# A change to a kernel

A Trainium2 kernel in raw Bass for eight cores. Each change is traced through the code before it is run; then its result is given, and at the end why.

## The inputs

From the reference program:

~~~python
D_MODEL = 1024
BATCH = 1
SEQ = 16384
DEPTH = 1
DEC_BATCH = 2
DEC_SEQ = 8192
PAST_LEN = 128
N_GROUPS = 3
WINDOWS = (128, 512, 2048)
DILATIONS = (1, 4, 16)
HEADS_PER_GROUP = 8
HEAD_DIM = 64
ATTN_WIDTH = HEADS_PER_GROUP * HEAD_DIM
QKV_WIDTH = N_GROUPS * ATTN_WIDTH
CONV_WIDTH = 512
CONV_K = 3
N_BRANCH = 2
IN_WIDTH = 3 * QKV_WIDTH + ATTN_WIDTH + 4 * CONV_WIDTH + N_BRANCH * D_MODEL
RMS_EPS = 1e-6
NEG_BIG = -1e30
kernel_name = "hybrid_dilated_attn_shortconv_encoder"
def setup_inputs(seed: int = 0) -> dict:
    key = jax.random.key(seed)
    ks = jax.random.split(key, 10)
    f32 = jnp.float32
    x_prompt = jax.random.normal(ks[0], (BATCH, SEQ, D_MODEL), f32)
    x_sample = jax.random.normal(ks[1], (DEC_BATCH, DEC_SEQ, D_MODEL), f32)
    norm_g = 1.0 + 0.02 * jax.random.normal(ks[2], (DEPTH, D_MODEL), f32)
    w_in = jax.random.normal(ks[3], (DEPTH, D_MODEL, IN_WIDTH), f32) * D_MODEL ** -0.5
    b_gate = 0.01 * jax.random.normal(ks[4], (DEPTH, N_BRANCH * D_MODEL), f32)
    conv_w = jax.random.normal(ks[5], (DEPTH, CONV_K, CONV_WIDTH), f32) * CONV_K ** -0.5
    w_attn_out = jax.random.normal(ks[6], (DEPTH, ATTN_WIDTH, D_MODEL), f32) * ATTN_WIDTH ** -0.5
    w_conv_out = jax.random.normal(ks[7], (DEPTH, CONV_WIDTH, D_MODEL), f32) * CONV_WIDTH ** -0.5
    w_o = jax.random.normal(ks[8], (DEPTH, D_MODEL, D_MODEL), f32) * D_MODEL ** -0.5
    final_g = 1.0 + 0.02 * jax.random.normal(ks[9], (D_MODEL,), f32)
    return {"x_prompt": x_prompt, "x_sample": x_sample, "norm_g": norm_g, "w_in": w_in,
            "b_gate": b_gate, "conv_w": conv_w, "w_attn_out": w_attn_out,
            "w_conv_out": w_conv_out, "w_o": w_o, "final_g": final_g}
~~~

## The kernel

This version passes the check below. Parts that the changes do not touch are left out, as marked.

~~~python
import contextlib
import heapq
import numpy as np
import ml_dtypes
import concourse.bass as bass
import concourse.mybir as mybir
from concourse.bass_utils import run_bass_kernel_spmd
F32 = mybir.dt.float32
BF16 = mybir.dt.bfloat16
AF = mybir.ActivationFunctionType
ALU = mybir.AluOpType
NCORES = 8
D = 1024
INW = 9216
TOK_CORE = 4096
NHALF = 2
NOWN = 2048
WIN = 4096
XROWS = 6144
EPS = 1e-6
DIL = (1, 4, 16)
VB_T = 192
C_Q, C_K, C_V, C_ZA, C_HC, C_GB, C_GC, C_ZB, C_G = 0, 1536, 3072, 4608, 5120, 5632, 6144, 6656, 7168
CF_HB, CF_CW, CF_FL, CF_BG, CF_MH, CF_EPS = 0, 16, 28, 32, 48, 49
R16 = [4 * (p % 4) + p // 4 for p in range(16)]
SLOT = ({0: 0, 1: 1, 2: 2, 3: 3}, {2: 2, 3: 3, 4: 0, 5: 1})
def _slopes():
    n = 24
    s = 2.0 ** (-8.0 * np.arange(1, n + 1) / n)
    return s.astype(np.float32).reshape(3, 8)
def _tile_off(g):
    idx = np.arange(128)
    if g == 0:
        return 16 * (4 * (idx // 64) + idx % 4) + np.array(R16)[idx % 64 // 4]
    if g == 1:
        return 4 * (16 * (idx // 64) + idx % 16) + idx % 64 // 16
    return idx
def _etab():
    sl = _slopes()
    out = np.zeros((24, 128, 256), np.float32)
    for g in range(3):
        off = _tile_off(g).astype(np.int64)
        for t, base in enumerate((-64, 64)):
            delta = (off[:, None] + base) - off[None, :]
            ad = np.abs(delta)
# ... lines 46 to 51 left out
def _patterns():
    p = np.zeros((128, 6, 64), np.float32)
    for g in range(3):
        lower = _tile_off(g) < 64
        p[:, g, :] = lower[:, None]
        p[:, 3 + g, :] = (~lower)[:, None]
    return p.astype(ml_dtypes.bfloat16).reshape(128, 6 * 64)
class Ref:
    __slots__ = ("a", "cells", "n")
    def __init__(self, a, cells, n):
        self.a = a
        self.cells = cells
        self.n = n
class Buf:
    def __init__(self, space, cell, byte0, ap2d, isz):
        self.space, self.cell, self.byte0, self.isz = space, cell, byte0, isz
        self.t, self.off, self.ps = ap2d.tensor, ap2d.offset, ap2d.ap[0][0]
        self.w = ap2d.ap[1][1]
        self.memo = {}
# ... lines 71 to 87 left out
    def cols(self, c0, n, p0=0, npart=128):
        return self.ap(c0, [[1, n]], p0, npart)
# ... lines 90 to 92 left out
LAT = {"pe": 0.25, "act": 0.12, "dve": 0.12, "pool": 0.6}
class Recorder:
    def __init__(self):
        self.ops = []
        self.lastw = {}
        self.readers = {}
        self.tag = ""
# ... lines 100 to 143 left out
        def offer(o):
            for n in o.engs:
                cand[n].append(o)
# ... lines 147 to 242 left out
def build_program():
    nc = bass.Bass("TRN2", target_bir_lowering=False)
    R = Recorder()
    xw = nc.dram_tensor("xw", [XROWS, D], F32, kind="ExternalInput")
    wblk = nc.dram_tensor("wblk", [88 * 128, 1024], F32, kind="ExternalInput")
    gvec = nc.dram_tensor("gvec", [D], F32, kind="ExternalInput")
    fgvec = nc.dram_tensor("fgvec", [D], F32, kind="ExternalInput")
    cfp_d = nc.dram_tensor("cfp", [128, 32], F32, kind="ExternalInput")
    cbf_d = nc.dram_tensor("cbf", [128, 512], BF16, kind="ExternalInput")
    et_d = nc.dram_tensor("etab", [4 * 128, 1536], BF16, kind="ExternalInput")
    y_d = nc.dram_tensor("y", [TOK_CORE, D], F32, kind="ExternalOutput")
    ck_d = nc.dram_tensor("ck", [12 * 128, 2048], BF16)
    cv_d = nc.dram_tensor("cv", [12 * 128, 16 * VB_T], BF16)
    NSP, NPOOL = 48, 24
    with contextlib.ExitStack() as es:
        def sb(name, shape, dt):
            return es.enter_context(nc.sbuf_tensor(name, shape, dt))
        YB = 119 * 1024
        hnT_t = sb("hnT", [128, 8 * WIN], BF16)
# ... lines 262 to 270 left out
        ps_t = es.enter_context(nc.psum_tensor("ps", [128, 4096], F32))
        sem = {n: es.enter_context(nc.semaphore("s_" + n)) for n in ("pe", "act", "dve", "pool", "rt")}
        for i in range(NSP):
            sem["d_sp%d" % i] = es.enter_context(nc.semaphore("d_sp%d" % i))
        for i in range(NPOOL):
            sem["d_pool%d" % i] = es.enter_context(nc.semaphore("d_pool%d" % i))
        hnT = Buf("hnT", 128, 0, hnT_t[:], 2)
# ... lines 278 to 286 left out
        def yb(kb, nbytes, dt):
            lo = int(kb * 1024)
            assert lo % 32 == 0 and lo + nbytes <= YB, (kb, nbytes)
            a = Y_t[:, lo // 2:(lo + nbytes) // 2]
            if dt == F32:
                a = a.bitcast(F32)
            return Buf("Y", 128, lo, a, 4 if dt == F32 else 2)
# ... lines 294 to 334 left out
        def c_act(n):
            return 0.17 + n * 0.00084
        def c_dve(n):
            return 0.16 + n * 0.00107
        def c_dve2(n):
            return 0.15 + n * 0.00053
        def act(out, in_, func, scale=1.0, bias=None, accum=None):
            kw = {}
            rd, wr = [in_], [out]
            if bias is not None:
                kw["bias"] = bias.a
                rd.append(bias)
            if accum is not None:
                kw["accum_out"] = accum.a
                wr.append(accum)
            R.add("act", [lambda e: e.activation(out=out.a, in_=in_.a, func=func, scale=scale, **kw)],
                  c_act(in_.n) + (0.2 if accum is not None else 0), rd, wr)
        def tt(out, a, b, op, fast=False, eng="dve"):
            R.add(eng, [lambda e: e.tensor_tensor(out=out.a, in0=a.a, in1=b.a, op=op)],
                  c_dve2(out.n) if fast else c_dve(out.n), [a, b], [out])
        def stt(out, a, scalar, b, op0, op1, eng="dve"):
            rd = [a, b]
            sc = scalar
            if isinstance(scalar, Ref):
                rd.append(scalar)
                sc = scalar.a
            R.add(eng, [lambda e: e.scalar_tensor_tensor(out=out.a, in0=a.a, scalar=sc, in1=b.a, op0=op0, op1=op1)],
                  c_dve(out.n), rd, [out])
        def ts(eng, out, a, s1, s2, op0, op1=None, cost=None):
            rd = [a]
            sc1 = s1
            if isinstance(s1, Ref):
                rd.append(s1)
                sc1 = s1.a
            kw = {"op1": op1} if op1 is not None else {}
            R.add(eng, [lambda e: e.tensor_scalar(out=out.a, in0=a.a, scalar1=sc1, scalar2=s2, op0=op0, **kw)],
                  cost if cost is not None else c_dve(out.n), rd, [out])
        def copy(out, in_, engs=("act", "dve"), dcost=None):
            if isinstance(engs, str):
                engs = (engs,)
            costs = tuple(c_act(in_.n) if n == "act" else (dcost or c_dve(in_.n)) for n in engs)
            o = R.add(engs, None, costs, [in_], [out])
            def fn(e):
                if o.eng == "act":
                    return e.activation(out=out.a, in_=in_.a, func=AF.Copy)
                return e.tensor_copy(out=out.a, in_=in_.a)
            o.fns = [fn]
        def mm_cost(n, k):
            return max(n, 64) / 2400.0 + 0.0023
        def pe(mms, writes):
            rd = {}
            for m in mms:
                rd[id(m[1])] = m[1]
                rd[id(m[2])] = m[2]
            fns = [(lambda e, m=m: e.matmul(m[0].a, lhsT=m[1].a, rhs=m[2].a, start=m[3], stop=m[4])) for m in mms]
            R.add("pe", fns, sum(mm_cost(m[2].n, m[5]) for m in mms), list(rd.values()), writes)
# ... lines 391 to 399 left out
                def giving(e, fn=fns[give]):
                    fence["n"] += 1
                    return fn(e).then_inc(sem["rt"], 1)
                def taking(e, fn=fns[take]):
                    return fn(e)._wait_ge(sem["rt"], fence["n"])
# ... lines 405 to 407 left out
        def transposes(pairs, writes):
            rd = {id(i): i for _, i in pairs}
            fns = [(lambda e, o=o, i=i: e.transpose(out=o.a, in_=i.a, identity=ident.a)) for o, i in pairs]
            R.add("pe", fns, 0.0575 * len(pairs), list(rd.values()) + [ident], writes)
        def dma(q, out, in_, reads, writes, us, kind="d"):
            return R.add(q, [lambda e: e.dma_start(out=out, in_=in_)], 0.45 if q == "sp" else 0.6, reads, writes, (kind, us))
        def dma_tr(out, in_, us):
            R.add("sp", [lambda e: e.dma_start_transpose(out=out.a, in_=in_.a)], 1.3, [in_], [out], ("t", us))
        def dram_ref(name, i):
            return Ref(None, frozenset([(name, i)]), 0)
# ... lines 418 to 430 left out
        def own0(h):
            return 64 + 128 * h
        def own_rhs(h, kt, c):
            b = kt * WIN + 1024 * c
            if h == 0:
                return hnT.ap(b + 64, [[256, 4], [1, 128]])
            return hnT.ap(b + 192, [[256, 4], [-192, 2], [1, 64]])
        UNITS = [(0, 0), (0, 1), (0, 2)] + [(hp, g) for hp in (1, 2, 3) for g in (2, 1, 0)]
        FIRST_CONV = (1, 0)
        def unit_group(h, u):
            return 24 * h + u + (h == 0 and u > 0)
        def conv_group(h, ct):
            return 1 if (h, ct) == (0, 0) else 24 * h + 12 + ct
        seq = [None] * 48
        for h in range(NHALF):
            for u, (hp, g) in enumerate(UNITS):
                grp = [c + g * 512 + hp * 128 for c in (C_Q, C_K, C_V)]
                if u % 3 == 1 and hp > 0:
# ... lines 449 to 457 left out
        PLACE = {2: (1, 0, 3)}
        def wload(k, js=range(4), after=(), behind=None):
            if k >= len(seq):
                return
            assert wst["i"] - 1 <= k <= wst["i"]
            wst["i"] = k + 1
            for j in js:
                if j >= len(seq[k]):
                    continue
                col = seq[k][j]
                s = wslot(k, j)
                src = bass.AP(wblk, (col // 128) * 128 * 1024, [[1024, 128], [1, 1024]])
                o = wbf.cols(s * 1024, 1024)
                d = dma("pool", o.a, src, list(after), [o], 1.7)
                if behind is not None:
                    d.deps.add(behind.i)
        def wslot(k, j):
            assert wst["i"] > k
            return 4 * (k % 2) + PLACE.get(k, range(4))[j]
        def w_lhsT(s, kt):
            return wbf.cols(s * 1024 + kt * 128, 128)
        ring = {"r": tuple(range(8)), "i": 0, "at": dict.fromkeys(range(8), 0)}
        def use_bank(b):
            ring["i"] += 1
            ring["at"][b] = ring["i"]
            return b
        def next_bank(among=None):
            return use_bank(min(among or ring["r"], key=lambda b: (ring["at"][b], b)))
        def proj(bk, s, parts):
            mms = []
            for rhs, out in parts:
                for kt in range(8):
                    mms.append((out, w_lhsT(s, kt), rhs(kt), kt == 0, kt == 7, 128))
            pe(mms, [bankv[bk].cols(0, 512)])
        def proj_own(bk, s, h, c, by_block=False):
            if by_block:
                for j in range(4):
                    proj(bk, s, [(lambda kt: hnT.cols(kt * WIN + (4 * c + j) * 256 + 64, 128),
                                  bankv[bk].cols(128 * j, 128))])
                return
            proj(bk, s, [(lambda kt: own_rhs(h, kt, c), bankv[bk].cols(0, 512))])
        R_stat = {"i": 0}
        def stat_pair(np_=128):
            c0 = 2 * (R_stat["i"] % 16)
            R_stat["i"] += 1
            return stat.cols(c0, 1, 0, np_), stat.cols(c0 + 1, 1, 0, np_)
        def root(ms, rs, np_=128):
            mh = cf.cols(CF_MH, 1, 0, np_)
            R.add("pool", [lambda e: e.tensor_tensor(out=rs.a, in0=ms.a, in1=mh.a, op=ALU.pow)], 0.65, [ms, mh], [rs])
            return rs
        def rms_stat(src, junk, np_=128):
            ms, rs = stat_pair(np_)
            act(junk, src, AF.Square, scale=1.0 / 32, accum=ms)
            ts("pool", ms, ms, EPS, None, ALU.add, cost=0.25)
            return root(ms, rs, np_)
        lnc = {}
        def oldest(bufs):
            b = min(bufs, key=lambda b: lnc.get(b, 0))
            lnc[b] = 1 + max(lnc.values(), default=0)
            return b
        def ln_tile(loads, dsts, xts, xns, gb, junk, bank, after=(), kind="late"):
            xt, xn = oldest(xts), oldest(xns)
            x_all, n_all = xt.cols(0, 1024), xn.cols(0, 1024)
            parts = [dram_ref("part%d" % xt.byte0, k) for k in range(len(loads))]
            for k, (row0, dims, p0, np_) in enumerate(loads):
                o = xt.cols(0, 1024, p0, np_)
                d = dma("sp", o.a, bass.AP(xw, row0 * D, [[st * D, n] for st, n in dims] + [[1, D]]), list(after),
# ... lines 525 to 531 left out
            if kind == "d" and bank is None:
                for half, (b, eng) in enumerate(((2, "dve"), (3, "dve"))):
                    c0 = 512 * half
                    pb = bankb[b]
# ... lines 536 to 550 left out
        def load_vec(v, buf):
            o = buf.cols(0, 1024)
            dma("sp", o.a, bass.AP(v, 0, [[0, 128], [1, D]]), [], [o], 1.7)
        def ln_own(p, bank):
            return ln_tile([(16 * 64 + R16[p], [(16, 128)], 0, 128)], [(p * 256 + 64, [[1, 128]], 0, [[1, 128]])],
                    xt0e, xn0, gb0, jk0, bank, kind="d")
        def ln_span(c, i0s, n, bank):
            loads = [(16 * i0 + c, [(16, n), (4, 4)], 4 * n * k, 4 * n) for k, i0 in enumerate(i0s)]
            dsts = [(1024 * c + i0, [[256, 4], [1, n]], 4 * n * k, [[1, 4], [4, n]]) for k, i0 in enumerate(i0s)]
            ln_tile(loads, dsts, xt0, xn0, gb0, jk0, bank)
        def ln_beside():
# ... lines 562 to 574 left out
        def ln_h1(seg, pp, after):
            p = 2 * pp
            to = [(hnT, (p + j) * 256 + SLOT[1][4] * 64, WIN) if seg == 4 else (segV, 64 * (p + j), 1024) for j in range(2)]
            ln_tile([(1024 * seg + R16[p], [(16, 64)], 0, 64), (1024 * seg + R16[p + 1], [(16, 64)], 64, 64)],
                    [to[j] + (64 * j, 64) for j in range(2)], xt1, xn1, gb1, jk1, None, after)
        def seg_in(c):
            copy(hnT.ap(1024 * c + SLOT[1][5] * 64, [[WIN, 8], [256, 4], [1, 64]]),
                 segV.ap(256 * c, [[1024, 8], [64, 4], [1, 64]]), "dve", dcost=1.4)
        NFIRST = (1, 4, 16)
        NKT = (17, 20, 32)
        def tile_dims(g, first, isz):
            if g == 0:
                return 0 if first else 16, [[isz, 1]]
            if g == 1:
                return 0 if first else 4, [[5 * isz, 4]]
            return 0 if first else 16, [[isz, 16]]
# ... lines 591 to 604 left out
        def pieces(h, g, hp, par, k, by_block=(), vt=vtV):
# ... lines 606 to 610 left out
            def setup():
                nf = NFIRST[g]
                ones = {0: [[VB_T // 2, 17 - h]], 1: [[5 * VB_T // 2, 4], [VB_T // 2, 5 - h]],
                        2: [[VB_T // 2, 32 - 16 * h]]}[g]
                t0 = {0: h, 1: h, 2: 16 * h}[g]
                o = vbF[par].ap(t0 * VB_T // 2 + 32, ones + [[1, 32]])
                R.add("pool", [lambda e: e.memset(o.a, 1.0019378662109375)], 0.3 + 0.001 * o.n, [], [o])
                m0, mdims = tile_dims(g, h == 0, VB_T)
                copy(vb_b.ap(m0 * VB_T + 64, mdims + [[1, 64]]), patt.ap((g if h == 0 else 3 + g) * 64, [[0, nf], [1, 64]]),
                     "dve", dcost=0.2 + 0.00027 * 64 * nf)
                if h == 1:
                    carry(1, g, hp, par)
            def piece(s, parts, evac):
                def f():
                    bk = next_bank()
                    proj(bk, s, parts(bankv[bk]))
                    copy(*evac(bankv[bk]))
                return f
            def own(s, c, dst, src):
                def f():
                    bk = next_bank()
                    proj_own(bk, s, h, c, c in by_block)
                    copy(dst, bankv[bk].ap(*src))
                return f
            def tr(t0s, cols):
                def f():
                    bk = next_bank()
                    pb = bankb[bk]
                    n = len(t0s)
                    transposes([(pb.cols(j * 128, 128), vt.cols(c, 128)) for j, c in enumerate(cols)],
                               [pb.cols(0, 1024)])
                    st = t0s[1] - t0s[0] if n > 1 else 1
                    copy(vb_b.ap(t0s[0] * VB_T, [[VB_T * st, n], [128, 2], [1, 64]]),
                         pb.ap(0, [[128, n], [64, 2], [1, 64]]))
                return f
            def tr_dma(t0, n, st, col):
                def f():
                    for hh in range(2):
                        dma_tr(vb_b.ap(t0 * VB_T + 128 * hh, [[VB_T * st, n], [1, 64]]),
                               vt.cols(col, 128 * n, 64 * hh, 64), 0.11 * n)
                return f
            I4 = (0, [[128, 4], [4, 32], [1, 4]])
            FLAT = (0, [[1, 512]])
            if g == 2:
                def keys(half_, c):
                    (pos, n), = runs(h, o0 - 64 + 128 * half_, 128)
                    return piece(sk, lambda bv: [(lambda kt: hnT.ap(kt * WIN + 1024 * c + pos, [[256, 4], [1, 128]]),
                                                  bv.cols(0, 512))],
                                 lambda bv: (kt_b.cols(half_ * 2048 + c * 512, 512), bv.cols(0, 512)))
                def vals(half_, c):
                    def f():
                        bk = next_bank()
                        bv = bankv[bk]
                        mms = []
                        (pos, n), = runs(h, o0 - 64 + 128 * half_, 128)
                        for j in range(4):
                            for kt in range(8):
                                mms.append((bv.cols(j * 128, 128), hnT.cols(kt * WIN + (4 * c + j) * 256 + pos, 128),
                                            w_lhsT(sv, kt), kt == 0, kt == 7, 128))
                        pe(mms, [bv.cols(0, 512)])
                        copy(vb_b.ap((half_ * 16 + 4 * c) * VB_T, [[VB_T, 4], [128, 2], [1, 64]]),
                             bv.ap(0, [[128, 4], [64, 2], [1, 64]]))
# ... lines 673 to 677 left out
            elif g == 1:
                def q_piece(c):
                    def parts(bv):
                        return [(lambda kt, pos=pos, n=n: hnT.ap(kt * WIN + 1024 * c + pos, [[16, n // 16], [256, 4], [1, 16]]),
                                 bv.cols(256 * j, n * 4)) for j, (pos, n) in enumerate(runs(h, o0, 128))]
                    return piece(sq, parts, lambda bv: (qtV[par].cols(c * 512, 512), bv.cols(0, 512)))
                if h == 0:
                    def own1(s, c, buf):
                        return piece(s, lambda bv: [(lambda kt: hnT.ap(kt * WIN + 1024 * c + 64, [[16, 8], [256, 4], [1, 16]]),
                                                     bv.cols(0, 512))],
                                     lambda bv: (buf.cols(640 * c + 64, 512), bv.cols(0, 512)))
                    def edge1(s, buf):
                        return piece(s, lambda bv: [(lambda kt, side=side: hnT.ap(kt * WIN + 48 + 144 * side, [[256, 16], [1, 16]]),
                                                     bv.cols(256 * side, 256)) for side in range(2)],
                                     lambda bv: (buf.ap(0, [[576, 2], [640, 4], [1, 64]]), bv.ap(0, [[256, 2], [64, 4], [1, 64]])))
# ... lines 693 to 699 left out
                    def step1(s, x, buf, col, dims):
                        def parts(bv):
                            out = []
                            for ih in range(2):
                                (pos, _), = runs(h, o0 - 16 + 32 * x + 16 * ih, 16)
                                out.append((lambda kt, pos=pos: hnT.ap(kt * WIN + pos, [[256, 16], [1, 16]]),
                                            bv.ap(64 * ih, [[128, 4], [1, 64]])))
                            return out
                        return piece(s, parts, lambda bv: (buf.ap(col, dims), bv.ap(0, [[128, 4], [1, 128]])))
# ... lines 709 to 714 left out
                def keys0(s, c, buf):
                    def parts(bv):
                        out, off = [], 0
                        for pos, n in runs(h, o0 + 4, 128):
                            out.append((lambda kt, pos=pos, n=n: hnT.ap(kt * WIN + 1024 * c + pos, [[256, 4], [1, n]]),
                                        bv.cols(0, 512) if n == 128 else bv.ap(off, [[128, 4], [1, n]])))
                            off += n
                        return out
                    return piece(s, parts, lambda bv: (buf.ap(128 + 16 * c, [[4, 4], [64, 32], [1, 4]]), bv.ap(*I4)))
                def edge0(s, buf):
                    return piece(s, lambda bv: [(lambda kt: hnT.ap(kt * WIN + o0 - 4, [[256, 16], [132, 2], [1, 4]]),
                                                 bv.cols(0, 128))],
                                 lambda bv: (buf.ap(0, [[4, 16], [33 * 64, 2], [1, 4]]), bv.ap(0, [[8, 16], [4, 2], [1, 4]])))
                def own0_(s, c, buf):
                    return (own(s, c, buf.ap(64 + 16 * c, [[4, 4], [64, 32], [1, 4]]), I4) if h == 0 else keys0(s, c, buf))
                def q0(c):
                    return own(sq, c, qtV[par].ap(16 * c, [[4, 4], [64, 32], [1, 4]]), I4)
# ... lines 732 to 746 left out
            def keep():
                if h == 0:
                    carry(0, g, hp, par)
            rest.append(keep)
            return setup, by_chunk, rest
        def flat(h, u, k):
            hp, g = UNITS[u]
            s, bc, rest = pieces(h, g, hp, u % 2, k)
            return [s] + [p for c in bc for p in c] + rest
        prc = {"i": 0}
        def group(g, par, es_, c, first):
            def tiles(x):
                if g == 0:
                    n = 4 * c + x
                    return n, n, n + 1
                if g == 1:
                    return 4 * c + x, 5 * c + x, 5 * c + x + 1
                return 4 * c + x, 4 * c + x, 16 + 4 * c + x
# ... lines 765 to 767 left out
            def scores():
                mms = []
                for x in range(4):
                    q, lo, hi = tiles(x)
                    for t, kt_ in enumerate((lo, hi)):
                        for hh in range(2):
                            mms.append((bankv[2 + 2 * hh + x // 2].cols((x % 2) * 256 + t * 128, 128),
                                        ktV[par].cols(kt_ * 128, 128, 64 * hh, 64),
                                        qtV[par].cols(q * 128, 128, 64 * hh, 64), True, True, 64))
                return mms
            def probs():
                for hh in range(2):
                    p = pr.cols(hh * 1024, 1024)
                    act(p, bank2[2 + 2 * hh].cols(0, 1024), AF.Exp, scale=0.125)
                    p4 = pr.ap(hh * 1024, [[256, 4], [1, 256]])
                    tt(p4, p4, etv.ap(es_ * 1536 + (g * 2 + hh) * 256, [[0, 4], [1, 256]]), ALU.mult, fast=True)
# ... lines 784 to 816 left out
        def step(grp):
            prev, pend[0] = pend[0], grp
            sc = (grp or prev)[0]()
            if prev is not None:
                prev[4].extend(next_bank((0, 1, 6, 7)) for _ in range(2))
            if prev is None:
                tiled(sc, (2, 3, 4, 5))
# ... lines 824 to 830 left out
        def fin_gate(h, sza, cc, th):
            bk = next_bank()
            bv = bankv[bk].cols(0, 512)
            proj_own(bk, sza, h, cc)
            act(th, bv, AF.Tanh, scale=0.5)
            stt(th, th, 1.0, bv, ALU.add, ALU.mult)
# ... lines 837 to 849 left out
        def fin_both(h, hp, sza, cc):
            th = thV[cc % 2].cols(0, 512)
            fin_gate(h, sza, cc, th)
            fin_rest(hp, cc, th)
        def load_et(i, after=()):
            o = etv.cols((i % 2) * 1536, 1536)
            dma("sp", o.a, bass.AP(et_d, (i % 4) * 128 * 1536, [[1536, 128], [1, 1536]]), list(after), [o], 1.25)
        def masks(h):
            if h == 0:
                ts("dve", patt.cols(0, 192), cbf.cols(0, 192), cf.cols(CF_FL, 1), 1.0, ALU.mult, ALU.add)
            else:
                ts("dve", patt.cols(192, 192), cbf.cols(192, 192), cf.cols(CF_FL + 3, 1), 1.0, ALU.mult, ALU.add)
        def attention(h, more=()):
            fin = []
            for u in range(12):
                hp, g = UNITS[u]
                gi = u % 3
                R.tag = "att%d.%d" % (h, u)
                if gi == 1:
                    if h * 4 + hp + 1 < 8:
                        load_et(h * 4 + hp + 1, [hnT.cols(15 * 256 + 64, 128)] if h + hp == 0 else ())
                k2 = unit_group(h, u + 2)
                if u < 11:
                    wload(k2)
                    nxt = flat(h, u + 1, unit_group(h, u + 1))
                else:
                    nxt = [lambda cc=cc: conv_chunk(h, FIRST_CONV[h], cc) for cc in range(4)]
                per = (len(nxt) + 3) // 4
                for c in range(4):
                    if u == 11 and c == 1:
                        wload(k2, (0, 1, 2))
                    if u == 11 and c == 3:
                        for cc in range(4):
                            fin_gate(h, wslot(unit_group(h, 11), 3), cc, thL[cc].cols(0, 512))
                    step(group(g, u % 2, (h * 4 + hp) % 2, c, gi == 0))
                    if (u, c) in more:
                        more[u, c]()
                    if gi == 0 and fin:
                        fin.pop(0)()
                    for _ in range(per):
                        if nxt:
                            nxt.pop(0)()
                while nxt:
                    nxt.pop(0)()
                if gi == 2 and u < 11:
                    fin = [(lambda cc=cc, hp=hp, k=k2: fin_both(h, hp, wslot(k, 3), cc)) for cc in range(4)]
            wload(k2, (3,))
            step(None)
        cvc = {"i": 0}
        def conv_chunk(h, ct, cc, buf=conv_buf[0], by_block=False):
            CH = [[128, 4], [1, 128]]
# ... lines 901 to 903 left out
            hcs, thb = hcs_[k].cols(0, 512), thb_[k].cols(0, 512)
            bs = [next_bank() for _ in range(4)]
            for b_, j in zip(bs, (0, 1, 3, 2)):
                proj_own(b_, wslot(conv_group(h, ct), j), h, cc, by_block)
            b_hc, b_gc, b_zb, b_gb = (bankv[b_].cols(0, 512) for b_ in bs)
            act(hcs, b_hc, AF.Copy)
            tt(u_.ap(4 * cc * 130 + 1, [[130, 4], [1, 128]]), bankv[bs[1]].ap(0, CH),
               hcs_[k].ap(0, CH), ALU.mult)
            act(thb, b_zb, AF.Tanh, scale=0.5)
            stt(thb, thb, 1.0, b_zb, ALU.add, ALU.mult)
            tt(gz.cols(cc * 512, 512), b_gb, thb, ALU.mult)
        def conv_end(h, ct, buf=conv_buf[0]):
            u_, gz, hcs_, _, ca = buf
            cw = [cf.cols(CF_CW + ct * 3 + k, 1) for k in range(3)]
            beside = u_.ap(129, [[15 * 130 - 129, 2]])
            if h == 0:
                k = cvc["i"] % 2
                cvc["i"] += 1
                b1, b2 = next_bank(), next_bank()
                s_hc, s_gc = (wslot(conv_group(h, ct), j) for j in range(2))
                edge = lambda kt: ex.cols(3 * kt, 3)
                proj(b1, s_hc, [(edge, bankv[b1].cols(0, 3))])
                proj(b2, s_gc, [(edge, bankv[b2].cols(0, 3))])
                hcs = hcs_[k].cols(0, 3)
                act(hcs, bankv[b1].cols(0, 3), AF.Copy)
                tt(beside, bankv[b2].cols(0, 2), hcs_[k].cols(0, 2), ALU.mult)
                tt(ue.cols(2 * ct, 1), bankv[b2].cols(2, 1), hcs_[k].cols(2, 1), ALU.mult)
                copy(ue.cols(2 * ct + 1, 1), u_.cols(15 * 130 + 128, 1), "dve", dcost=0.2)
            else:
                copy(beside, ue.cols(2 * ct, 2), "dve", dcost=0.2)
            U = lambda r0, nr, c0: u_.ap(r0 * 130 + c0, [[130, nr], [1, 128]])
            A = lambda r0, nr: ca.ap(r0 * 128, [[128, nr], [1, 128]])
            ts("dve", A(0, 16), U(0, 16, 1), cw[1], None, ALU.mult, cost=1.29)
            for dst, src, n, c0, w in ((4, 0, 12, 1, 0), (1, 12, 3, 1, 0), (0, 15, 1, 0, 0),
                                       (0, 4, 12, 1, 2), (12, 1, 3, 1, 2), (15, 0, 1, 2, 2)):
                stt(A(dst, n), U(src, n, c0), cw[w], A(dst, n), ALU.mult, ALU.add)
            stt(gconv.cols(ct * NOWN, NOWN), ca.cols(0, NOWN), 0.5, gz.cols(0, NOWN), ALU.mult, ALU.mult)
        def conv(h):
            w = FIRST_CONV[h]
            ring["r"] = tuple(range(8))
            for ct in range(w, 4):
                R.tag = "conv%d.%d" % (h, ct)
                if ct > w:
                    wload(conv_group(h, ct) + 1)
                    for cc in range(4):
                        conv_chunk(h, ct, cc)
                        if ct - w in (1, 2) and cc % 2:
                            i = 2 * (ct - w - 1) + cc // 2
                            fin_rest(3, i, thL[i].cols(0, 512))
                conv_end(h, ct)
        mgc = {"i": 0}
        def merge(h):
            base = 24 * h + 16
            ring["r"] = tuple(range(8))
            for dt_ in range(8):
                R.tag = "merge%d.%d" % (h, dt_)
                s_ga, s_gc, s_o = (wslot(base + dt_, j) for j in range(3))
                wload(base + dt_ + 1)
                if h == 0 and dt_ == 0:
                    load_vec(gvec, gb1)
                if h == 0 and dt_ < 5:
                    for t in range((0, 4, 7, 10, 13)[dt_], (4, 7, 10, 13, 16)[dt_]):
                        ln_h1(4 + t % 2, t // 2, [mergedV.cols(3 * 4096 + (dt_ - 1) * 512, 512)] if dt_ else ())
                if h == 0 and dt_ == 5:
                    load_vec(fgvec, fgV[0])
                if dt_ in (5, 6):
                    for j in range(4):
                        d_ = 4 * (dt_ - 5) + j
                        o = woV.cols(d_ * 1024, 1024)
                        dma("pool", o.a, bass.AP(wblk, (80 + d_) * 128 * 1024, [[1024, 128], [1, 1024]]), [], [o], 1.7)
                for cc in range(4):
                    k = mgc["i"] % 2
                    mgc["i"] += 1
                    tga, tgc = tgaV[k].cols(0, 512), tgcV[k].cols(0, 512)
                    bs = [next_bank() for _ in range(4)]
                    proj_own(bs[0], s_ga, h, cc)
                    proj_own(bs[1], s_gc, h, cc)
                    for j, gv in enumerate((gattn, gconv)):
                        o = bankv[bs[2 + j]].cols(0, 512)
                        pe([(o, wbf.cols(s_o * 1024 + (4 * j + ct) * 128, 128), gv.cols(ct * NOWN + cc * 512, 512),
                             ct == 0, ct == 3, 128) for ct in range(4)], [o])
                    b_a, b_c, o_a, o_c = (bankv[b_].cols(0, 512) for b_ in bs)
                    act(tga, b_a, AF.Tanh, scale=0.5, bias=cf.cols(CF_HB + dt_, 1))
                    act(tgc, b_c, AF.Tanh, scale=0.5, bias=cf.cols(CF_HB + 8 + dt_, 1))
                    stt(tga, tga, 1.0, o_a, ALU.add, ALU.mult)
                    stt(tgc, tgc, 1.0, o_c, ALU.add, ALU.mult)
                    tt(mergedV.cols(cc * 4096 + dt_ * 512, 512), tga, tgc, ALU.add)
        def sqrt_recip(ms, rs, bias):
            R.add("act", [lambda e: e.activation(out=ms.a, in_=ms.a, func=AF.Sqrt, bias=bias.a)], 0.3, [ms, bias], [ms])
            R.add("dve", [lambda e: e.reciprocal(out=rs.a, in_=ms.a)], 0.1, [ms], [rs])
            return rs
        eps = cf.cols(CF_EPS, 1)
        def out_load(h, p):
            xb = xt3[h][p % len(xt3[h])]
            row0 = 16 * own0(h) + R16[p]
            xt = xb.cols(0, 1024)
            dma("sp", xt.a, bass.AP(xw, row0 * D, [[16 * D, 128], [1, D]]), [], [xt], 1.7)
            return xb, row0
        def out_product(o, p, c0, n):
            pe([(o, mergedV.cols((p // 4) * 4096 + d_ * 512 + (p % 4) * 128, 128), woV.cols(d_ * 1024 + c0, n),
                 d_ == 0, d_ == 7, 128) for d_ in range(8)], [o])
        def out_tile(h, p, b0):
            xb, row0 = out_load(h, p)
            xt = xb.cols(0, 1024)
            for nh in range(2):
                out_product(bankv[b0 + nh].cols(0, 512), p, 512 * nh, 512)
            stt(xt, bank2[b0].cols(0, 1024), 0.5, xt, ALU.mult, ALU.add)
            ms, rs = stat_pair()
            act(jk3.cols(0, 1024), xt, AF.Square, scale=1.0 / 32, accum=ms)
            sqrt_recip(ms, rs, eps)
            def scaled():
                stt(xt, xt, rs, fgV[h].cols(0, 1024), ALU.mult, ALU.mult)
                dma("sp" if h else "pool", bass.AP(y_d, (row0 - 1024) * D, [[16 * D, 128], [1, D]]), xt.a, [xt],
                    [dram_ref("y", row0)], 1.7)
            return scaled
        def out_last(p, banks, waiting):
            xb, row0 = out_load(1, p)
            part = []
            for (c0, n), b in zip(((0, 512), (512, 256), (768, 256)), banks):
                o, xh = bankv[b].cols(0, n), xb.cols(c0, n)
                out_product(o, p, c0, n)
                ms, rs = stat_pair()
                stt(xh, o, 0.5, xh, ALU.mult, ALU.add)
                act(jk3.cols(0, n), xh, AF.Square, scale=1.0 / 32, accum=ms)
                part.append((ms, rs))
                if c0 == 0:
                    waiting[0]()
            (m0, r0), (m1, _), (m2, rs) = part
            R.add("dve", [lambda e: e.tensor_scalar(out=r0.a, in0=m0.a, scalar1=m1.a, scalar2=EPS, op0=ALU.add,
                                                    op1=ALU.add)], 0.1, [m0, m1], [r0])
            waiting[1]()
            sqrt_recip(m2, rs, r0)
            for nh in range(2):
                xh = xb.cols(512 * nh, 512)
                stt(xh, xh, rs, fgV[1].cols(512 * nh, 512), ALU.mult, ALU.mult)
                dma("sp", bass.AP(y_d, (row0 - 1024) * D + 512 * nh, [[16 * D, 128], [1, 512]]), xh.a, [xh],
                    [dram_ref("y", row0 + nh * TOK_CORE)], 0.9)
        R.tag = "start"
        ring["r"] = (0, 1, 4, 5, 6, 7)
        grow, one = yb(96, 4096, F32), yb(100, 512, F32)
        g_in, ones = grow.cols(0, 1024, 0, 1), one.cols(0, 128, 0, 1)
        idle = yb(100.5, 1024, BF16)
        R.add("dve", [lambda e: e.memset(ones.a, 1.0)], 0.1, [], [ones])
        R.add("dve", [lambda e: e.memset(idle.cols(0, 512).a, 0.0)], 0.2, [], [idle.cols(0, 512)])
        def warm(n, after=()):
            o, w, x = bankv[5].cols(0, 512), idle.cols(0, 128), idle.cols(0, 512)
            R.add("pe", [lambda e: e.matmul(o.a, lhsT=w.a, rhs=x.a, start=True, stop=True)] * n, 0.43 * n,
                  [w, x] + list(after), [o])
        bcount = {"i": 0}
        def ln_bank():
            bcount["i"] += 1
            return 2 + bcount["i"] % 2
        wload(0, (2, 1))
        R.add("dve", [lambda e: e.memset(cf.cols(CF_MH, 1).a, -0.5)], 0.1, [], [cf.cols(CF_MH, 1)])
        R.add("dve", [lambda e: e.memset(cf.cols(CF_EPS, 1).a, EPS)], 0.1, [], [cf.cols(CF_EPS, 1)])
        dma("sp", g_in.a, bass.AP(gvec, 0, [[D, 1], [1, D]]), [], [g_in], 0.1)
        dma("sp", ident.a, bass.AP(cbf_d, 384, [[512, 128], [1, 128]]), [], [ident], 0.1)
        f_in, pat_in = cf.cols(CF_CW, 32), cbf.cols(0, 384)
        dma("pool", f_in.a, cfp_d.ap(), [], [f_in], 0.2)
        dma("pool", pat_in.a, bass.AP(cbf_d, 0, [[512, 128], [1, 384]]), [], [pat_in], 0.3)
        warm(4)
        for j in range(2):
            b = bankv[6 + j].cols(0, 512)
            pe([(b, ones, grow.cols(512 * j, 512, 0, 1), True, True, 128)], [b])
            copy(gb0.cols(512 * j, 512), b, "act")
        for _ in range(13):
            warm(2)
        xload = [ln_own(0, None)]
        wload(0, (0,), behind=xload[0])
        for p in (1, 2, 3):
            xload.append(ln_own(p, None))
            wload(1, ((0, 1, 3)[p - 1],), behind=xload[p])
        setup, chunks, rest = pieces(0, 0, 0, 0, 0, by_block=(0, 1))
        for c in range(4):
            R.tag = "start%d" % c
            ring["r"] = (0, 1, 4, 6, 7) if c == 0 else (0, 1, 4, 5, 6, 7)
            for f in chunks[c]:
                f()
            if c == 0:
                for p in (0, 0, 0, 1, 1):
                    warm(2, [hnT.cols(7 * WIN + p * 256 + 64, 128)])
            for j in range(4):
                if c < 3:
                    xload.append(ln_own(4 * c + 4 + j, ln_bank()))
                    if c == 0 and j == 0:
                        wload(1, (2,), behind=xload[4])
                else:
                    ln_span(j, (48, 192), 16, ln_bank())
            conv_chunk(0, 0, c, conv_buf[1], c < 2)
            if c == 0:
                for f in (lambda: ts("dve", cf.cols(CF_HB, 16), cf.cols(CF_BG, 16), 0.5, None, ALU.mult, cost=0.2),
                          lambda: masks(0), lambda: masks(1)):
                    f()
                    R.ops[-1].deps.add(xload[4].i)
                setup()
        R.tag = "start4"
        ln_beside()
        load_et(0, [hnT.cols(15 * 256 + 64, 128)])
        conv_end(0, 0, conv_buf[1])
        for f in rest:
            f()
        wload(2, after=[hnT.cols(12 * 256 + 64, 128)])
        def halo(c):
            def f():
                for i0s, n in (((0,), 32), ((32, 208), 16), ((224,), 32)):
                    ln_span(c, i0s, n, next_bank())
            return f
        late = []
        for h in range(NHALF):
            ring["r"] = (0, 1, 6, 7)
            attention(h, {uc: halo(c) for c, uc in enumerate(((0, 2), (0, 3), (1, 0), (1, 1)))} if h == 0 else ())
            conv(h)
            merge(h)
            R.tag = "out%d" % h
            if h == 0:
                ring["r"] = (0, 1, 4, 5)
                wload(24 + 1)
                s0, _, nxt = pieces(1, 0, 0, 0, 24, vt=vtV2)
                for c in range(4):
                    seg_in(c)
                nxt = nxt[:4] + nxt[6:14] + nxt[4:6] + nxt[14:]
                for p in range(16):
                    R.tag = "out%d.%d" % (h, p)
                    late.append(out_tile(h, p, (2, 6)[p % 2]))
                    if p:
                        late.pop(0)()
                    if p == 12:
                        s0()
                    if p >= 4:
                        nxt.pop(0)()
                late.pop(0)()
                while nxt:
                    nxt.pop(0)()
            else:
                load_vec(fgvec, fgV[1])
                for p in range(15):
                    late.append(out_tile(h, p, 2 * (p % 4)))
                    if 0 < p < 14:
                        late.pop(0)()
                out_last(15, (6, 7, 0), late)
        R.tag = ""
        order = R.schedule(400)
        count, dcount, sp_knows = R.assign(order, NSP, NPOOL)
        engs = ("pe", "act", "dve", "pool")
        sp_tail = [o for o in order if o.eng == "sp"][-3:]
        tail_names = [o.token[0] for o in sp_tail]
        needed = {n: set() for n in engs}
        for o in order:
            for s, v in o.waits:
                if s in needed:
                    needed[s].add(v)
        for n in engs:
            needed[n].add(count[n])
        rank = {n: {c: i + 1 for i, c in enumerate(sorted(v))} for n, v in needed.items()}
        with nc.Block() as block:
            def make(kind):
                def body(e):
                    for o in order:
                        if o.eng != kind:
                            continue
                        if o is sp_tail[0]:
                            for s, v in dcount.items():
                                if s not in tail_names and sp_knows.get(s, 0) < v:
                                    e.wait_ge(sem[s], v)
                        w = [(sem[s], rank[s][v] if s in rank else v) for s, v in o.waits]
                        emb = w.pop() if w and o.dma is None else None
                        for sh, v in w:
                            e.wait_ge(sh, v)
                        for j, fn in enumerate(o.fns):
                            ins = fn(e)
                            if j == 0 and emb is not None:
                                ins._wait_ge(emb[0], emb[1])
                        o.ins = ins
                        if o.dma is not None:
                            ins.then_inc(sem[o.token[0]], 16)
                        elif o.token[1] in rank[kind]:
                            ins.then_inc(sem[kind], 1)
                    if kind == "sp":
                        for s in tail_names:
                            e.wait_ge(sem[s], dcount[s])
                        for n in engs:
                            if sp_knows.get(n, 0) < count[n]:
                                e.wait_ge(sem[n], rank[n][count[n]])
                return body
            for kind, name in (("sp", "sync"), ("act", "scalar"), ("dve", "vector"), ("pe", "tensor"), ("pool", "gpsimd")):
                getattr(block, name)(make(kind))
    build_program.order = order
    return nc
_CACHE = {}
def _core_layout():
    lay = []
    for c in range(4):
        lay.append((0, 4096 * c, 16384))
    for b in range(2):
        for c in range(2):
            lay.append((1 + b, 4096 * c, 8192))
    return lay
def kernel(x_prompt, x_sample, norm_g, w_in, b_gate, conv_w, w_attn_out, w_conv_out, w_o, final_g):
    x_prompt = np.asarray(x_prompt, np.float32)
    x_sample = np.asarray(x_sample, np.float32)
    seqs = [x_prompt[0], x_sample[0], x_sample[1]]
    lay = _core_layout()
    if "nc" not in _CACHE:
        _CACHE["nc"] = build_program()
        _CACHE["etab"] = _etab()
        _CACHE["pat"] = _patterns()
        _CACHE["idn"] = np.eye(128, dtype=np.float32).astype(ml_dtypes.bfloat16)
    nc = _CACHE["nc"]
    w1 = np.asarray(w_in, np.float32)[0].reshape(8, 128, 72, 128).transpose(2, 1, 0, 3).reshape(72 * 128, 1024)
    w2 = np.stack([np.asarray(w_attn_out, np.float32)[0], np.asarray(w_conv_out, np.float32)[0]])
    w2 = w2.reshape(2, 4, 128, 8, 128).transpose(3, 2, 0, 1, 4).reshape(8 * 128, 1024)
    w3 = np.asarray(w_o, np.float32)[0]
    wblk = np.ascontiguousarray(np.concatenate([w1, w2, w3], axis=0))
    gvec = np.ascontiguousarray(np.asarray(norm_g, np.float32)[0])
    fgvec = np.ascontiguousarray(np.asarray(final_g, np.float32))
    bg = np.asarray(b_gate, np.float32)[0].reshape(16, 128).T
    cw = np.asarray(conv_w, np.float32)[0].reshape(3, 4, 128).transpose(2, 1, 0).reshape(128, 12)
    cbf = np.ascontiguousarray(np.concatenate([_CACHE["pat"], _CACHE["idn"]], axis=1))
    in_maps = []
    for (sid, t0, S) in lay:
        xs = seqs[sid]
        xwin = np.zeros((XROWS, D), np.float32)
        lo, hi = t0 - 1024, t0 + 5120
        a, b = max(lo, 0), min(hi, S)
        xwin[a - lo:b - lo] = xs[a:b]
        flags = np.zeros((128, 4), np.float32)
        if t0 == 0:
            flags[:, 0] = -1.0
        if t0 + 4096 == S:
            flags[:, 3] = -1.0
        cfp = np.ascontiguousarray(np.concatenate([cw, flags, bg], axis=1).astype(np.float32))
        in_maps.append({"xw": xwin, "wblk": wblk, "gvec": gvec, "fgvec": fgvec, "cfp": cfp, "cbf": cbf,
                        "etab": _CACHE["etab"]})
    res = run_bass_kernel_spmd(nc, in_maps, core_ids=list(range(NCORES)))
    ys = [np.asarray(r["y"], np.float32) for r in res.results]
    y_prompt = np.concatenate(ys[0:4], axis=0)[None]
    y_sample = np.stack([np.concatenate(ys[4:6], axis=0), np.concatenate(ys[6:8], axis=0)], axis=0)
    return (y_prompt, y_sample)
~~~

## The check

Each version is built for the chip and then run in the instruction-level simulator with its race detector on. The run must end, and the outputs must be finite and agree with the reference within bounds. A version can fail by a data race, a semaphore race, a deadlock, NaN or inf, wrong values, a read of memory that it has not written, or a refusal by the build. The simulator fills memory that was never written with NaN and refuses most reads of bytes that still belong to an earlier tile. The race detector takes semaphore waits and drains, with what follows from them, as order. Queue order serves between TensorE's matmuls and transposes, except in the row-tile case below; on another engine it does not order a compute instruction's write after an earlier compute instruction's read, whatever the distance. It also counts as data races, when nothing orders them, two engines on one PSUM bank and 32-partition quadrant, reads included; two matmuls from different row tiles of one tiling mode into one bank and quadrant; and two Pool instructions in which different Q7 cores both read or both write the same 16 partitions, the cores being counted from each operand's start partition. A wait on an engine's compute instruction covers its earlier compute instructions. Most reads of SBUF or PSUM bytes last written under another tensor's name are refused, padding included.

## Change 1, to the kernel above

~~~diff
--- before.py
+++ after.py
@@ -1111,7 +1111,7 @@
         late = []
         for h in range(NHALF):
             ring["r"] = (0, 1, 6, 7)
-            attention(h, {uc: halo(c) for c, uc in enumerate(((0, 2), (0, 3), (1, 0), (1, 1)))} if h == 0 else ())
+            attention(h, {uc: halo(c) for c, uc in enumerate(((0, 3), (1, 0), (1, 0), (1, 1)))} if h == 0 else ())
             conv(h)
             merge(h)
             R.tag = "out%d" % h
~~~

### Trace

1. The diff has one hunk, the dict passed as `more` to `attention` for h = 0. Its key tuple goes from `((0, 2), (0, 3), (1, 0), (1, 1))` to `((0, 3), (1, 0), (1, 0), (1, 1))`. It touches the times at which `halo(c)` is recorded, the hnT columns those calls fill, and the banks they take from ring (0, 1, 6, 7). No name, shape or semaphore declaration is new.

2. The comprehension `{uc: halo(c) for c, uc in enumerate(...)}` is run by hand.
   - c = 0 sets key (0, 3) to halo(0).
   - c = 1 sets (1, 0) to halo(1).
   - c = 2 sets (1, 0) again, now to halo(2).
   - c = 3 sets (1, 1) to halo(3).

   A Python dict keeps the last value of a key, so three entries remain and halo(1) is held by nobody. `if (u, c) in more: more[u, c]()` calls each entry once: halo(0) at (0, 3), halo(2) at (1, 0), halo(3) at (1, 1).

3. What halo(1) would have written: `ln_span(c, i0s, n, ...)` with i0s/n of (0,)/32, (32, 208)/16 and (224,)/32. Its `dsts` start at `1024 * c + i0` with dims [256, 4] and [1, n]. For c = 1 these are, in blocks 4 to 7 of each kt plane, positions 0..31, 32..47, 208..223 and 224..255. In kt plane 0 the first block is columns 1024..1071 and 1232..1279.

4. Does another printed writer cover those positions? `ln_own(p, ...)` writes `p * 256 + 64` for 128 columns, so positions 64..191. The start calls `ln_span(j, (48, 192), 16, ...)` for j = 0..3 cover 48..63 and 192..207. Together they leave 0..47 and 208..255 of blocks 4..7 unwritten. `ln_h1` and `seg_in` refill hnT slots only from merge(0) onward, after attention(0) in the recording. `ln_beside` is left out; its name and its place before `conv_end` suggest the `ex` columns, but its body cannot be seen. The original code needed halo(1) for exactly these columns.

5. Are the missing columns read in half 0? While u = 1 runs, `nxt = flat(h, u + 1, ...)` prepares UNITS[2] = (0, 2), so g = 2. Its `keys(half_, c)` uses `runs(h, o0 - 64 + 128 * half_, 128)` and reads `hnT.ap(kt * WIN + 1024 * c + pos, [[256, 4], [1, 128]])`. `runs` is left out, but with the own window at 64 and 128 keys per half, half 0 plausibly begins at position 0 and half 1 at 128. For c = 1 and half 0 the moving operand's first block is columns 1024..1151 of kt plane 0, of which 1024..1071 have no writer. For half 1, positions 128..255 include the unwritten 208..255. `vals` reads the same positions of blocks 4..7 as stationary operand.

6. What do these bytes hold? hnT has its own `sbuf_tensor` allocation, and no printed view of another name lies over it, Y being a separate tensor. They are therefore not an earlier tile's bytes. They are never-written SBUF, which the simulator fills with NaN. The matmul sums NaN into PSUM, `copy` carries it into the key buffer and the V blocks, and `scores` feeds it to Exp. Could the mask rescue it? `patt` and the memset fill only the 64 columns at +64 of each V block, beside the V values; those at +0 and +128 stay NaN. A zero from `etv` times NaN is still NaN. The values reach gattn, merge and y.

7. Does the later time of halo(0) break anything by itself? It now runs at (0, 3), before any unit-2 piece, since those are taken at u = 1. halo(2) and halo(3) keep their places. Each takes its bank by `next_bank(0, 1, 6, 7)`, and dependencies are recorded from the Refs, so the moved halo(0) looks ordered. `gather`, `schedule` and `assign` are left out. Their waits come from recorded reads and writes; fewer operations remove both the producers and the waits on them, so no wait is left without its increment.

8. Weighing: the dropped halo(1) is certain on every schedule, since it is a matter of Python keys. No new race or deadlock is seen. The first consequence is a TensorE read of NaN-filled hnT columns in unit (0, 2). It could be labelled a read of unwritten memory, but the simulator fills such bytes rather than refusing them, and only bytes of another tensor are refused. The forecast is NaN on the way to the output, with the unwritten-read label as the close rival.

Verdict before the run: it produces NaN or inf (chance of passing: 2 in 100).

### Result

The version read memory that it had not written, or went out of bounds.

~~~text
RuntimeError: Attempt to read data for sbuf tensor hnT (id: 6) accessed memory that's partially uninitialized
~~~

## Trying a fix

Steps 2 and 5 found this. The message names `hnT` as partially uninitialized, matching columns that only `halo(1)` fills; it prints no columns. A repair can record `halo(1)` and `halo(2)` both at (1, 0), before unit (0, 2)'s pieces, keeping `halo(0)` at (0, 3).

~~~diff
--- before.py
+++ after.py
@@ -1112,5 +1112,5 @@
         for h in range(NHALF):
             ring["r"] = (0, 1, 6, 7)
-            attention(h, {uc: halo(c) for c, uc in enumerate(((0, 3), (1, 0), (1, 0), (1, 1)))} if h == 0 else ())
+            attention(h, {(0, 3): halo(0), (1, 0): lambda: (halo(1)(), halo(2)()), (1, 1): halo(3)} if h == 0 else ())
             conv(h)
             merge(h)
~~~

All four halo chunks are recorded again, in their old order, and `more[u, c]()` runs before that step's `nxt` pieces, so the writes precede unit (0, 2)'s reads. Six `ln_span` calls now stand together at (1, 0) and shift the banks taken and the schedule. Dependencies follow the recorded Refs, so only an order-sensitive hazard in left-out code remains as a risk. A pass is likely. Chance of passing: 88 in 100.

The patched version passed the check.

The run confirms that four recorded halo chunks with `halo(0)` at (0, 3) and `halo(1)` at (1, 0) pass the check; it was not run on a chip. The patch cures the fault and gives up no part of the change. "columns that only `halo(1)` fills" is too wide: `ln_h1` for seg 4 later writes positions 0..63 of each block. Before those writes it rests on `ln_beside`, whose body is left out.

## Why change 1 failed

The rule is that the simulator refuses a matmul's read of SBUF that nothing has written, even where the same read also covers written columns. A `keys` or `vals` piece for c = 1, which spans 128 positions per block, mixes both. Before the change, four distinct keys kept all four chunks, with `halo(1)` at (0, 3), ahead of unit (0, 2)'s pieces. On a chip the missing writes would leave old bytes to be used as normalised tokens (not run).

The trace in hindsight. The forecast reached the true cause but named the wrong first symptom: NaN was expected, and the simulator refused the read. Steps 2 to 5 decided it.

Step 8 is false where it says "the simulator fills such bytes rather than refusing them, and only bytes of another tensor are refused". Step 6's path through Exp to y was therefore never reached in this run.

Step 5 rested on a guess about `runs`, step 4 inferred `ln_beside` from its name, and step 7 rested on unseen scheduling code. The refusal shows that hnT has a reader of unwritten columns, but not whether the later `halo(0)` was sound. The patched version also records `halo(0)` at (0, 3), and its pass settles that for the check.

To carry over. When a change edits a tuple that becomes dict keys, list the resulting entries and confirm that each writer still runs before the first read of its columns. Treat a missing SBUF writer as a refused read here, before following NaN downstream.
